# A change to a kernel

A Trainium2 kernel in raw Bass. Each change is traced through the code before it is run; then its result is given, and at the end why.

## The inputs

From the reference program:

~~~python
D_MODEL = 1024
BATCH = 1
SEQ = 512
DEPTH = 1
HEAD_DIM = 64
SWA_Q_HEADS = 8
SWA_KV_HEADS = 2
SWA_GROUP = SWA_Q_HEADS // SWA_KV_HEADS
WINDOW = 128
DIFF_HEADS = 4
DIFF_V_DIM = 2 * HEAD_DIM
SWA_WIDTH = SWA_Q_HEADS * HEAD_DIM
DIFF_WIDTH = DIFF_HEADS * DIFF_V_DIM
MIX_WIDTH = SWA_WIDTH + DIFF_WIDTH
QA_COLS = SWA_Q_HEADS * HEAD_DIM
KA_COLS = SWA_KV_HEADS * HEAD_DIM
VA_COLS = SWA_KV_HEADS * HEAD_DIM
QB_COLS = DIFF_HEADS * 2 * HEAD_DIM
KB_COLS = DIFF_HEADS * 2 * HEAD_DIM
VB_COLS = DIFF_HEADS * DIFF_V_DIM
IN_COLS = QA_COLS + KA_COLS + VA_COLS + QB_COLS + KB_COLS + VB_COLS
IN_SPLITS = (QA_COLS, QA_COLS + KA_COLS, QA_COLS + KA_COLS + VA_COLS,
             QA_COLS + KA_COLS + VA_COLS + QB_COLS,
             QA_COLS + KA_COLS + VA_COLS + QB_COLS + KB_COLS)
Q_BLOCK = 128
D_FF = 4 * D_MODEL
CONV_WIDTH = 3
EPS = 1e-6
N_HEADS = 16
ATTN_WIDTH = N_HEADS * HEAD_DIM
KV_LATENT = 128
IDX_HEADS = 8
IDX_DIM = 64
TOPK_MAX = 256
RNN_WIDTH = 1024
def setup_inputs(seed=0):
    out = dict(first_inputs(seed))
    for name, value in second_inputs(seed + 1).items():
        if name != "x":
            out[name + "_2"] = value
    return out
def setup_inputs(seed=0):
    import zlib
    import numpy as np
    out = dict(_drawn_inputs(seed))
    spreads = {}
    factors = {'diff_lq1': 8.0,
     'conv_b': 2.714,
     'norm_gain_2': 6.655,
     'b_merge_2': 37.799,
     'kv_norm_gain_2': 8.0,
     'idx_ln_gain_2': 8.0,
     'idx_ln_bias_2': 8.0,
     'conv_b_2': 24.26,
     'b_rg_a_2': 64.0,
     'b_rg_x_2': 64.0,
     'final_norm_gain_2': 31.111}
    for name, (base, spread) in spreads.items():
        noise = np.random.default_rng([zlib.crc32(name.encode()), seed]).standard_normal(out[name].shape)
        drawn = base * np.exp(spread * noise) if base else spread * noise
        out[name] = __import__('jax').numpy.asarray(drawn.astype(out[name].dtype))
    for name, factor in factors.items():
        out[name] = (out[name] * factor).astype(out[name].dtype)
    return out
~~~

## The kernel

This version passes the check below. Parts that the changes do not touch are left out, as marked.

~~~python
from contextlib import ExitStack
import concourse.bass as bass
from concourse import mybir
F32 = mybir.dt.float32
F32R = mybir.dt.float32r
I32 = mybir.dt.int32
ALU = mybir.AluOpType
ACT = mybir.ActivationFunctionType
AX_X = mybir.AxisListType.X
P = 128
S = 512
D = 1024
DC = D // P
NB = S // P
# ... lines 15 to 54 left out
def build(nc, panels, xT, cols_in, lamv_in, wi_in, rgw_in, uk_in, uv_in, outT):
    spill = nc.dram_tensor("x2_spill", (P, DC, S), F32, kind="Internal").ap()
    with ExitStack() as ctx:
# ... lines 58 to 73 left out
        PROJ = at("PROJ", [P, 18, S], 96)
# ... lines 75 to 83 left out
        MR = at("MR", [P, S], 194)
        MSQ = at("MSQ", [P, DC, S], 96)
        Y1 = at("Y1", [P, DC, S], 142)
# ... lines 87 to 135 left out
        O512 = at("O512", [P, P], 203)
        O128 = at("O128", [P, P], 203.5)
# ... lines 138 to 142 left out
        PX = ctx.enter_context(nc.psum_tensor("PX", [P, 4, S], F32))
# ... lines 144 to 193 left out
        evac = sem("evac")
        consts = sem("consts")
        act_step = sem("act_step")
        dve_step = sem("dve_step")
        named = {}
        def once(name):
            if name not in named:
                named[name] = sem(name)
            return named[name]
# ... lines 203 to 236 left out
        def _(pool):
# ... lines 238 to 252 left out
            pool.memset(O512[:], 1.0 / 512).then_inc(consts, 1)
            pool.memset(O128[:], 1.0 / 128).then_inc(consts, 1)
# ... lines 255 to 267 left out
        def _(pe):
# ... lines 269 to 351 left out
                        pe.matmul(o, al, wh, start=False, stop=False)
                        mm = pe.matmul(o, ah, wl, start=False, stop=(half == 1 and c == 3))
                    if half == 1 and t < NB - 1:
                        mm.then_inc(once("dn_tile"), 1)
                mm.then_inc(panel_done, 1)
            def turn_back(norm, y, c, tiles):
                for t in tiles:
                    o = BANKS[norm][c][:, t * P:(t + 1) * P]
                    src = y[:, t, c * P:(c + 1) * P]
                    mm = pe.matmul(o, src, DG[:, t, :], start=True, stop=True)
                if NB - 1 in tiles:
                    mm.then_inc(once("tok_turned"), 1)
            def turn_all(norm, y, last_out):
                pe.wait_ge(once("tok_factor"), 4 * TURN[norm] + 2)
                for c in range(4):
                    turn_back(norm, y, c, (0, 1))
                pe.wait_ge(once("tok_factor"), 4 * TURN[norm] + 3)
                for c in range(4):
                    turn_back(norm, y, c, (2,))
                turn_back(norm, y, 4, (0, 1, 2))
                last_out()
                turn_back(norm, y, 5, (0, 1, 2))
                pe.wait_ge(once("tok_factor"), 4 * TURN[norm] + 4)
                for c in range(6):
                    turn_back(norm, y, c, (3,))
            def turn_rest(norm, y, new):
                def chunk_done(c):
                    pe.wait_ge(once(new), c + 1)
                    turn_back(norm, y, 6 + c, range(NB))
                return chunk_done
            pe.wait_ge(consts, 3)
            pe.wait_ge(raw_in[0], 16)
            keep_warm(14)
            gemm_norm("in1", "n1", SQ1, "x1_split")
            def turn_values(t, bank):
                tile = 5 if t == 0 else 13 + t
                for b in range(NB):
                    mm = pe.transpose(PX[:, bank, b * P:(b + 1) * P], PROJ[:, tile, b * P:(b + 1) * P], IDN[:])
                mm.then_inc(once("v_turned"), 1)
            def fill_piece(n):
                k, piece = divmod(n, 8)
                m, quarter = divmod(piece, 4)
                p = FIRST["fill1"][0] + k
                s = p % 2
                if piece == 0:
                    pe.wait_ge(w_lo, p + 1)
                    if k >= 1:
                        pe.wait_ge(evac, p)
                elif piece == 4:
                    pe.wait_ge(once("fill1_out"), k + 1)
                for c in (2 * quarter, 2 * quarter + 1):
                    for w, x in ((WH, XH), (WH, XL), (WL, XH)):
                        mm = pe.matmul(PX[:, 2, :], w[:, s, c, m * P:(m + 1) * P], x[:, c, :],
                                       start=(c == 0 and w is WH and x is XH), stop=(c == DC - 1 and w is WL))
                if piece == 3:
                    mm.then_inc(once("fill1_half"), 1)
                elif piece == 7:
                    mm.then_inc(panel_done, 1)
                elif n in (44, 45):
                    mm.then_inc(once("x1_free"), 1)
            def out_pass(o, p, t, c, c0, xh_first=False):
                s = p % 2
                wh, wl = (w[:, s].rearrange("p a b -> p (a b)")[:, (c - c0) * S:(c - c0 + 1) * S] for w in (WH, WL))
                xh, xl = (x[:, c, t * P:(t + 1) * P] for x in (XH, XL))
                pe.matmul(o, xh, wh, start=(c == c0), stop=False)
                pe.matmul(o, xl, wh, start=False, stop=False)
                return pe.matmul(o, xh, wl, start=False, stop=(c == c0 + 3))
            def low_piece(n):
                t, half = divmod(n, 2)
                p = FIRST["out1"][0] + t // 4
# ... lines 422 to 434 stand in the diff
                p = FIRST["out1"][0] + 2
                if c == 4:
                    pe.wait_ge(w_lo, p + 1)
                    pe.wait_ge(once("att_logits"), 62 if tiles[0] == 0 else 64)
                pe.wait_ge(once("mix_split"), c + 1)
                for t in tiles:
                    mm = out_pass(PG[:, t, :], p, t, c, 4)
                return mm
            def swa_scores(w):
                j, qb = divmod(w, NB)
                if w >= 2:
                    pe.wait_ge(once("att_logits"), 2 * w - 2)
                for m in range(2):
                    rows = slice(m * HD, (m + 1) * HD)
                    keys = slice(max(qb - 1, 0) * P, (qb + 1) * P)
                    mm = pe.matmul(PG[:, 2 * (w % 2) + m, 0:P if qb == 0 else 256], PROJ[rows, j, qb * P:(qb + 1) * P],
                                   PROJ[rows, 4, keys], start=True, stop=True)
                mm.then_inc(once("att_s"), 1)
            def diff_scores(w):
                h, qb = divmod(w - 16, NB)
                if qb == 0:
                    pe.wait_ge(evac, FIRST["fill1"][0] + (1, 3, 5, 6)[h])
                pe.wait_ge(once("att_logits"), 2 * w - 2)
                n = (qb + 1) * P
                for m in range(2):
                    rows = slice(m * HD, (m + 1) * HD)
                    mm = pe.matmul(PG[:, 2 * (w % 2) + m, 0:n], PROJ[rows, 6 + h, qb * P:(qb + 1) * P],
                                   PROJ[rows, 10 + h, 0:n], start=True, stop=True)
                mm.then_inc(once("att_s"), 1)
            def att_turn(w):
                qb = w % NB
                pe.wait_ge(once("att_probs"), w + 1)
                if w >= 1:
                    pe.wait_ge(once("att_copied"), w)
                if w < 16:
                    for m in range(2):
                        for b in range(1 if qb == 0 else 2):
                            to = m * 256 + (P if qb == 0 else b * P)
                            mm = pe.transpose(PX[:, 0, to:to + P], PD[w % 3][:, m, b * P:(b + 1) * P], IDN[:])
                else:
                    for kb in range(qb + 1):
                        mm = pe.transpose(PX[:, 0, kb * P:(kb + 1) * P], PD[w % 3][:, 0, kb * P:(kb + 1) * P], IDN[:])
                mm.then_inc(once("att_turned"), 1)
            def swa_pv(j):
                pe.wait_ge(once("att_copied"), NB * j + NB)
                if j == 0:
                    pe.wait_ge(once("v_copied"), 1)
                else:
                    pe.wait_ge(once("swa_out"), j)
                for kb in range(NB):
                    n = 256 if kb < NB - 1 else P
                    for m in range(2):
                        rows = slice(m * HD, (m + 1) * HD)
                        mm = pe.matmul(PX[rows, 3, kb * P:kb * P + n], VA[:, kb, rows], PTW[:, j % 2, m, kb * 256:kb * 256 + n],
                                       start=(kb == 0), stop=(kb == NB - 1), skip_group_check=True)
                mm.then_inc(once("swa_pv"), 1)
            def mix_sums(k):
                tiles = range(4) if k == 0 else [3 + k]
                if k == 0:
                    pe.wait_ge(consts, 9)
                    pe.wait_ge(once("v_copied"), 5)
                else:
# ... lines 497 to 503 stand in the diff
                pe.wait_ge(once("att_copied"), 16 + NB * h + NB)
                if h == 0:
                    pe.wait_ge(once("swa_out"), 4)
                else:
                    pe.wait_ge(once("diff_out"), h)
                for kb in range(NB):
                    mm = pe.matmul(PX[:, 3, kb * P:], VB[:, h, kb, :], PTD[:, h % 2, kb, kb * P:],
                                   start=(kb == 0), stop=(kb == NB - 1), skip_group_check=True)
                mm.then_inc(once("diff_pv"), 1)
            fill_piece(0)
            fill_piece(1)
            pe.wait_ge(evac, FIRST["in1"][0] + 3)
            swa_scores(0)
            swa_scores(1)
            turn_values(0, 1)
            for w in range(32):
                if w + 2 < 16:
                    swa_scores(w + 2)
                elif w + 2 < 32:
                    diff_scores(w + 2)
                if w < 23:
                    fill_piece(2 * w + 2)
                    fill_piece(2 * w + 3)
                elif w < 31:
                    low_piece(2 * (w - 23))
                    low_piece(2 * (w - 23) + 1)
                else:
                    high_chunk(4, (0, 1))
                att_turn(w)
                if w % NB == 0 and w >= NB:
                    swa_pv(w // NB - 1) if w <= 16 else diff_pv(w // NB - 5)
                if w in (9, 10, 16, 17):
                    t = {9: 1, 10: 2, 16: 3, 17: 4}[w]
                    pe.wait_ge(evac, FIRST["fill1"][0] + (2 if t < 3 else 4))
                    pe.wait_ge(once("v_copied"), t)
                    turn_values(t, 1)
                if w >= 18 and w % NB == 2:
# ... lines 541 to 548 stand in the diff
            pe.wait_ge(w_lo, p + 1)
            for t in range(NB):
                if t == 1:
                    pe.wait_ge(evac, p - 1)
                if t == 3:
                    pe.wait_ge(evac, p)
                o = PX[:, (0, 2, 3)[t], :] if t < 3 else PG[:, 0, :]
                for c in range(4, DC):
                    mm = out_pass(o, p, t, c, 4)
                mm.then_inc(once("y1_tile") if t < 3 else panel_done, 1)
            turn_all("n2", Y4, lambda: pe.wait_ge(evac, FIRST["out1"][0] + 4))
            def unit_turn(pre, src, u, qb, maps):
                pe.wait_ge(once(pre + "_probs"), u + 1)
                if u >= 1:
                    pe.wait_ge(once(pre + "_copied"), u)
                for m in range(maps):
                    for kb in range(qb + 1):
                        mm = pe.transpose(PX[:, m, kb * P:(kb + 1) * P], src[u % 3][:, m, kb * P:(kb + 1) * P], IDN[:])
                mm.then_inc(once(pre + "_turned"), 1)
            gemm_norm("up0", "n3", SQY, "x2_split", chunk_done=turn_rest("n2", Y4, "x2_new"))
            gemm("up1")
            for q, nxt in enumerate(["up2", "up3", None, None]):
                pe.wait_ge(once("a_lo"), 8 * (q + 1))
                for k in range(4):
                    down_panel(q, k)
                if nxt:
                    gemm(nxt)
            turn_all("n4", F4, lambda: pe.wait_ge(evac, FIRST["dn3"][0] + 4))
            def w_idx():
                pe.wait_ge(once("wi_split"), 1)
                for c in range(DC):
                    o = PX[0:8, 0, :]
                    pe.matmul(o, WIH[:, c, :], XH[:, c, :], start=(c == 0), stop=False)
                    pe.matmul(o, WIL[:, c, :], XH[:, c, :], start=False, stop=False)
                    mm = pe.matmul(o, WIH[:, c, :], XL[:, c, :], start=False, stop=(c == DC - 1))
                mm.then_inc(once("wx_ready"), 1)
            def kv_sums():
                pe.wait_ge(evac, FIRST["in2a"][0] + 1)
                pe.matmul(PX[:, 3, :], O128[:], CKV[:, 1, :], start=True, stop=True).then_inc(once("ln_mean"), 1)
                pe.wait_ge(once("kv_sq"), 1)
                pe.matmul(PX[:, 1, :], O128[:], CSQ[:, 0, :], start=True, stop=True).then_inc(once("kv_sum"), 1)
            def ln_sums():
                pe.wait_ge(once("ln_sq"), 1)
                pe.matmul(PX[:, 2, :], O128[:], CSQ[:, 1, :], start=True, stop=True).then_inc(once("ln_sum"), 1)
            def turns():
                pe.wait_ge(once("wxt"), 1)
                pe.wait_ge(once("ln_x"), 1)
                for b in range(NB):
                    mm = pe.transpose(PX[:, 3, b * 8:(b + 1) * 8], WXT[0:8, b * P:(b + 1) * P], IDN[0:8, 0:8])
                mm.then_inc(once("wx_turned"), 1)
            def idx_scores(u):
                qb, j = u // IDX_HEADS + 1, u % IDX_HEADS
                n = (qb + 1) * P
                rows = slice((j % 2) * HD, (j % 2) * HD + HD)
                if u == 0:
                    pe.wait_ge(once("idx_split"), 2)
                if u == 3:
                    pe.wait_ge(once("idx_split"), 3)
                if u >= 4:
                    pe.wait_ge(once("idx_relu"), u - 3)
                qh, ql = (q[rows, j // 2, qb * P:(qb + 1) * P] for q in (QIH, QIL))
                pe.matmul(PX[:, u % 4, 0:n], qh, KIH[rows, 0:n], start=True, stop=False)
                pe.matmul(PX[:, u % 4, 0:n], qh, KIL[rows, 0:n], start=False, stop=False)
                pe.matmul(PX[:, u % 4, 0:n], ql, KIH[rows, 0:n], start=False, stop=True).then_inc(once("idx_s"), 1)
            p0 = FIRST["in2a"][0]
            acc = once("n5_acc")
            one_panel(p0, p0 % 2, ready=(once("x3_split"), 0), chunk_done=turn_rest("n4", F4, "x3_new"))
            one_panel(p0 + 1, (p0 + 1) % 2,
                      quarter_done=lambda: mean_square("n5", [(acc, 1, SQF[:, 0, :]), (acc, 1, SQF[:, 1, :])]))
            kv_sums()
# ... lines 619 to 638 left out
            def filler(u):
# ... lines 640 to 648 left out
                elif piece == 4:
# ... lines 650 to 656 left out
                elif piece == 7:
# ... lines 658 to 729 left out
        def _(act):
# ... lines 731 to 756 left out
            def factor(name, dst, bank=1, count=1):
                if name != "n6":
                    act.preload_act_table_set("natural_log")
                act.wait_ge(once(name + "_sum"), count)
                step_(act.activation(dst, PX[:, bank, :], ACT.Ln, bias=EPST))
                act.wait_ge(act_step, step_.n)
                act.activation(dst, dst, ACT.Exp, scale=-0.5).then_inc(once(name + "_r"), 1)
# ... lines 764 to 783 left out
            def split(name, ready, src, cname=None, dst=XH, tiles=range(DC)):
                for c in tiles:
                    if ready is not None:
                        act.wait_ge(once(ready), c + 1)
                    if cname is None:
                        act.activation(dst[:, c, :], src[:, c, :], ACT.Copy).then_inc(once(name), 1)
                    else:
                        act.activation(dst[:, c, :], src[:, c, :], ACT.Copy, scale=col(cname, c)).then_inc(once(name), 1)
            for k in (1, 3):
                act.dma_start(XT[:, 2 * k:2 * k + 2, :], xT_chunks(k)).then_inc(loaded_x[k], 16)
            hi(0, 0, 0)
            act.wait_ge(loaded_c, 16)
            for k in range(4):
                act.wait_ge(loaded_x[k], 16)
                for c in (2 * k, 2 * k + 1):
                    act.activation(XH[:, c, :], XT[:, c, :], ACT.Copy, scale=col("attn_pre", c)).then_inc(once("x1_hi"), 1)
            hi(1, 1, 0)
            squares("n1", SQ1, XT)
            act.wait_ge(once("lam_dot"), 2)
            act.activation(LDOT, LDOT, ACT.Exp).then_inc(once("lam_exp"), 1)
            act.wait_ge(once("lru_abs"), 1)
            act.activation(SP[:, 8:16], SP[:, 0:8], ACT.Exp, scale=-1.0).then_inc(once("lru_exp"), 1)
            act.wait_ge(once("eps_set"), 1)
            factor("n1", R[:])
            for p in range(3):
                hi_ahead(p)
            def copy_values(t, bank):
                act.wait_ge(once("v_turned"), t + 1)
                dst = VA[:].rearrange("p a b -> p (a b)") if t == 0 else VB[:, t - 1].rearrange("p a b -> p (a b)")
                act.activation(dst, PX[:, bank, :], ACT.Copy).then_inc(once("v_copied"), 1)
            def att_exp(w):
                qb, s = w % NB, w % 3
                n = (qb + 1) * P if w >= 16 else P + 1 if qb == 0 else 257
                act.wait_ge(once("att_logits"), 2 * w + 2)
                for m in range(2):
                    ins = act.activation(PD[s][:, m, 0:n], PD[s][:, m, 0:n], ACT.Exp, bias=NM3[:, 2 * s + m:2 * s + m + 1],
                                         scale=-1.0, accum_out=DEN3[:, 2 * s + m:2 * s + m + 1])
                ins.then_inc(once("att_exp"), 1)
            def att_copy(w):
                qb = w % NB
                b = w // NB % 2
                if qb == 0 and w >= 2 * NB:
                    act.wait_ge(once("swa_pv") if w < 24 else once("diff_pv"), w // NB - 1 if w < 24 else w // NB - 5)
                act.wait_ge(once("att_turned"), w + 1)
                turned = PX[:, 0, :].rearrange("p (a b) -> p a b", b=256)
                if w < 16 and qb == 0:
                    ins = act.activation(PTW[:, b, :, 0:P], turned[:, :, P:256], ACT.Copy)
                elif w < 16:
                    ins = act.activation(PTW[:, b, :, qb * 256 - P:qb * 256 + P], turned, ACT.Copy)
                else:
                    ins = act.activation(PTD[:, b, 0:qb + 1, qb * P:(qb + 1) * P],
                                         PX[:, 0, 0:(qb + 1) * P].rearrange("p (a b) -> p a b", b=P), ACT.Copy)
                ins.then_inc(once("att_copied"), 1)
            def unit_copy(pre, dst, u, qb, maps):
                act.wait_ge(once(pre + "_turned"), u + 1)
                for m in range(maps):
                    ins = act.activation(dst(m, qb), PX[:, m, 0:(qb + 1) * P].rearrange("p (a b) -> p a b", b=P), ACT.Copy)
                ins.then_inc(once(pre + "_copied"), 1)
            def mix_square(k):
                act.wait_ge(once("diff_out") if k else once("swa_out"), k if k else 4)
                for c in range(4) if k == 0 else [3 + k]:
                    act.activation(MSQ[:, c, :], MIX[:, c, :], ACT.Square).then_inc(once("mix_sq"), 1)
            def mix_hi(k, tiles=None):
                for c in tiles or [3 + k]:
                    act.wait_ge(once("mix_y"), c + 1)
                    act.activation(XH[:, c, :], MIX[:, c, :], ACT.Copy).then_inc(once("mix_hi"), 1)
            copy_values(0, 1)
            att_exp(0)
            for w in range(32):
                if w + 1 < 32:
# ... lines 854 to 860 stand in the diff
                if w == 27:
                    hi_ahead(FIRST["out1"][0])
                if w == 31:
# ... lines 864 to 879 stand in the diff
            for t in range(NB):
                if t % 2 == 0:
                    act.wait_ge(*((once("y1_out"), 1) if t == 0 else (evac, FIRST["out1"][0] + 3)))
                half_squares("n2", Y4, t, 0, SQY)
            token_factors("n2", Y4, (evac, FIRST["out1"][0] + 4), SQY, FIRST["out1"][0] + 3)
            split("x2_hi", "x2_new", XT, "ffn_pre")
            squares("n3", SQY, XT)
            factor("n3", R[:])
            def up(q):
                p0 = FIRST[f"up{q}"][0]
                def conv0(c, k, b, p):
                    act.wait_ge(evac, p + 1)
                    for m in range(2):
                        ins = act.activation(C[:, b, m, :], U[:, b, m, :], ACT.Identity,
                                             bias=col("cb", k + 32 * m), scale=col("cw2", k + 32 * m))
                    ins.then_inc(once("conv0"), 1)
                def a_hi(c, n, b):
                    act.wait_ge(once("a_ready"), n)
                    act.activation(AH[:, q % 2, c, :] if isinstance(c, int) else
                                   AH[:, q % 2, bass.ds(c, 1), :].rearrange("p a n -> p (a n)"),
                                   Z[:, b, :], ACT.Copy).then_inc(once("a_hi"), 1)
                def tanh(n, b):
                    act.wait_ge(once("inner"), n)
                    act.activation(Z[:, b, :], Z[:, b, :], ACT.Tanh, scale=0.7978845608028654).then_inc(once("tanh"), 1)
                def panel(i, b, first):
                    p = i * 2 + (p0 + b)
                    c = i * 2 + b
                    n = c + 8 * q
                    act.wait_ge(panel_done, p + 1)
                    hi(None, (p0 + b) % 2, i + (p0 + b + 2) // 2)
                    conv0(c, n, b, p)
                    if not first:
                        a_hi(c - 1, n, 1 - b)
                    tanh(n + 1, b)
                panel(0, 0, True)
                panel(0, 1, False)
                with act.Fori(1, 4) as i:
                    panel(i, 0, False)
                    panel(i, 1, False)
                a_hi(7, 8 * q + 8, 1)
            up(0)
            up(1)
            hi_stage("dn0")
            up(2)
            hi_stage("dn1")
            up(3)
            hi_stage("dn2")
            p0 = FIRST["dn3"][0]
            act.preload_act_table_set("sqrt_and_others")
            for k in range(2):
                hi_ahead(p0 + k)
            for t in range(NB):
                if t % 2 == 0:
                    act.wait_ge(*((once("f_out"), 1) if t == 0 else (evac, p0 + 2)))
                half_squares("n4", F4, t, 0, SQF)
            hi_ahead(p0 + 2)
            token_factors("n4", F4, (evac, p0 + 4), SQF, p0 + 3)
            split("x3_hi", "x3_new", XT, "norm2")
            act.dma_start(WIR[:], wi_in).then_inc(loaded_wi, 16)
            squares("n5", SQF, XT)
            act.dma_start(spill, XT[:]).then_inc(spilled, 16)
            p0 = FIRST["in2a"][0]
            hi_ahead(p0)
            factor("n5", R[:])
            act.wait_ge(loaded_wi, 16)
            act.activation(WIH[:], WIR[:], ACT.Copy).then_inc(once("wi_hi"), 1)
            act.wait_ge(evac, p0 + 1)
            act.activation(CSQ[:, 0, :], CKV[:, 0, :], ACT.Square).then_inc(once("kv_sq"), 1)
            hi_ahead(p0 + 1)
            act.wait_ge(once("ln_x"), 1)
# ... lines 950 to 1087 left out
            for t in range(4):
                hi_ahead(p0 + t)
                split("m_hi", "m_ready", M2, tiles=(2 * t, 2 * t + 1))
# ... lines 1091 to 1093 left out
            factor("n6", R[:])
        @block.vector
        def _(dve):
# ... lines 1097 to 1107 left out
            def split(name, hi_name, src, cname=None, dh=XH, dl=XL, tiles=range(DC)):
                for c in tiles:
# ... lines 1110 to 1184 left out
            for d in (13, 11, 9, 7, 5, 3, 1):
                link(dve.tensor_tensor(SP[:, 16:24], SP[:, 16:24], SP[:, 8:16], ALU.mult))
                link(dve.tensor_scalar(SP[:, 16:24], SP[:, 16:24], 1.0 / d, None, ALU.add))
            link(dve.tensor_tensor(SP[:, 16:24], SP[:, 16:24], SP[:, 0:8], ALU.mult))
            link(dve.tensor_scalar(SP[:, 8:16], lru, -1.0, 0.0, ALU.mult, ALU.max))
            link(dve.scalar_tensor_tensor(out=SP[:, 0:8], in0=SP[:, 16:24], scalar=2.0, in1=SP[:, 8:16],
                                          op0=ALU.mult, op1=ALU.add))
            step_(dve.tensor_scalar(NEG_SP4, SP[:, 0:8], -4.0, None, ALU.mult))
            step_(dve.tensor_scalar(HALF_B, COL[:, COLS["b_rg_a"]:COLS["b_rg_a"] + 16], 0.5, None, ALU.mult))
            step_(dve.tensor_scalar(HALF_M, COL[:, COLS["b_merge"]:COLS["b_merge"] + 16], 0.5, None, ALU.mult))
            link(dve.tensor_scalar(POS_SP4, SP[:, 0:8], 4.0, None, ALU.mult))
            dve.wait_ge(once("n1_r"), 1)
            dve.wait_ge(once("q_scales"), 8)
            for k in range(3):
                dve.wait_ge(panel_done, k + 1)
                if k < 2:
                    for t in range(2):
                        ins = dve.scalar_tensor_tensor(out=PROJ[:, 2 * k + t, :], in0=PG[:, 2 * (k % 2) + t, :],
                                                       scalar=QSC[:, 2 * k + t:2 * k + t + 1], in1=R[:],
                                                       op0=ALU.mult, op1=ALU.mult)
                else:
                    ins = dve.tensor_tensor(two(PROJ, k), psum_of(k), rr(), ALU.mult)
                ins.then_inc(evac, 1)
            def att_logits(w):
                qb, s = w % NB, w % 3
                dve.wait_ge(once("att_s"), w + 1)
                if w >= 3:
                    dve.wait_ge(once("att_turned"), w - 2)
                n = (qb + 1) * P if w >= 16 else P if qb == 0 else 256
                if w < 16:
                    j = w // NB
                    dve.tensor_copy(PD[s][:, :, n:n + 1], NSK[:, 2 * j:2 * j + 2].rearrange("p (a b) -> p a b", b=1))
                for m in range(2):
                    if w < 16:
                        dist, first, slope = NDS[:, 256 - n:], NSK[:, 2 * j + m:2 * j + m + 1], SLOPES_1[PAIR_HEADS[j][m]]
                    else:
                        dist, first, slope = NECF[:, (3 - qb) * P:], 3e38, SLOPES_1[8 + w // NB - 4]
                    dve.tensor_tensor_reduce(out=PD[s][:, m, 0:n], in0=dist, in1=PG[:, 2 * (w % 2) + m, 0:n],
                                             scale=-slope, scalar=first, op0=ALU.add, op1=ALU.min,
                                             accum_out=NM3[:, 2 * s + m:2 * s + m + 1]).then_inc(once("att_logits"), 1)
            def att_probs(w):
                qb, s = w % NB, w % 3
                den = DEN3[:, 2 * s:2 * s + 2]
                dve.wait_ge(once("att_exp"), w + 1)
                link(dve.reciprocal(den, den))
                if w < 16:
                    n = P if qb == 0 else 256
                    for m in range(2):
                        ins = dve.tensor_scalar(PD[s][:, m, 0:n], PD[s][:, m, 0:n], den[:, m:m + 1], None, ALU.mult)
                else:
                    n = (qb + 1) * P
                    link(dve.tensor_scalar(RTL, den[:, 1:2], LAM, None, ALU.mult))
                    link(dve.tensor_scalar(PD[s][:, 1, 0:n], PD[s][:, 1, 0:n], RTL, None, ALU.mult))
                    ins = dve.scalar_tensor_tensor(out=PD[s][:, 0, 0:n], in0=PD[s][:, 0, 0:n], scalar=den[:, 0:1],
                                                   in1=PD[s][:, 1, 0:n], op0=ALU.mult, op1=ALU.subtract)
                ins.then_inc(once("att_probs"), 1)
            def fill1_out(k, m):
                tile = FILL_TILES[k][m]
                if m == 0:
                    dve.wait_ge(once("fill1_half"), k + 1)
                else:
                    dve.wait_ge(panel_done, FIRST["fill1"][0] + k + 1)
                if 6 <= tile < 10:
                    ins = dve.scalar_tensor_tensor(out=PROJ[:, tile, :], in0=PX[:, 2, :], scalar=SCALE / SLOPES_1[2 + tile],
                                                   in1=R[:], op0=ALU.mult, op1=ALU.mult)
                else:
                    ins = dve.tensor_tensor(PROJ[:, tile, :], PX[:, 2, :], R[:], ALU.mult)
                ins.then_inc(evac if m else once("fill1_out"), 1)
            def low_out(t):
                if t % 4 == 3:
# ... lines 1255 to 1261 stand in the diff
                dve.tensor_copy(MIX[:, j, :], PX[:, 3, :]).then_inc(once("swa_out"), 1)
            def mix_scale(k, tiles=None):
                dve.wait_ge(once("mix_r"), k + 1)
                for c in tiles or [3 + k]:
                    dve.scalar_tensor_tensor(out=MIX[:, c, :], in0=MIX[:, c, :],
                                             scalar=col("swa_out", c) if k == 0 else SUBLN,
                                             in1=MR[:], op0=ALU.mult, op1=ALU.mult).then_inc(once("mix_y"), 1)
            def mix_lo(k, tiles=None):
                for c in tiles or [3 + k]:
                    dve.wait_ge(once("mix_hi"), c + 1)
                    dve.tensor_tensor(XL[:, c, :], MIX[:, c, :], XH[:, c, :].bitcast(F32), ALU.subtract)\
                        .then_inc(once("mix_split"), 1)
            def diff_out(h):
                dve.wait_ge(once("diff_pv"), h + 1)
                dve.tensor_copy(MIX[:, 4 + h, :], PX[:, 3, :]).then_inc(once("diff_out"), 1)
            dve.wait_ge(once("distances"), 2)
            att_logits(0)
            att_logits(1)
            att_probs(0)
            for w in range(32):
                if w % 2 == 1 and w <= 23:
# ... lines 1283 to 1304 stand in the diff
            def first_half(norm):
                dve.wait_ge(once("tok_sum"), 8 * TURN[norm] + NB)
                dve.tensor_scalar(MSV, SSA, 1.0 / 1024, EPS, ALU.mult, ALU.add).then_inc(once("tok_half"), 1)
            def token_factor(norm, t):
                r = [RTK[:, 3 * t + k:3 * t + k + 1] for k in range(3)]
                if t == 0:
                    dve.wait_ge(once("tok_half"), TURN[norm] + 1)
                dve.wait_ge(once("tok_sum"), 8 * TURN[norm] + NB + t + 1)
                step_(dve.scalar_tensor_tensor(out=r[2], in0=SSB[:, t:t + 1], scalar=1.0 / 1024, in1=MSV[:, t:t + 1],
                                               op0=ALU.mult, op1=ALU.add))
                dve.wait_ge(once("tok_root"), 4 * TURN[norm] + t + 1)
                link(dve.reciprocal(r[0], MSR[:, t:t + 1]))
                link(dve.scalar_tensor_tensor(out=r[1], in0=r[0], scalar=r[2], in1=r[0], op0=ALU.mult, op1=ALU.mult))
                link(dve.tensor_scalar(r[1], r[1], -0.5, 1.5, ALU.mult, ALU.add))
                dve.tensor_scalar(DG[:, t, :], IDN[:], r[0], r[1], ALU.mult, ALU.mult).then_inc(once("tok_factor"), 1)
            p = FIRST["out1"][0] + 2
            dve.wait_ge(panel_done, p + 1)
            for k in range(2):
                dve.tensor_tensor(Y4[:, 2 * k:2 * k + 2, 0:S], PG[:, 2 * k:2 * k + 2, :], two(Y1, k), ALU.add)\
                    .then_inc(evac if k else once("y1_out"), 1)
            lo_ahead(p)
            for t in range(NB):
                if t < 3:
                    dve.wait_ge(once("y1_tile"), t + 1)
                else:
                    dve.wait_ge(panel_done, p + 2)
                dve.tensor_tensor(Y4[:, t, S:], PX[:, (0, 2, 3)[t], :] if t < 3 else PG[:, 0, :], PROJ[:, 14 + t, :], ALU.add)\
                    .then_inc(once("tok_y") if t < 3 else evac, 1)
                if t == 1:
                    first_half("n2")
                if t in (1, 2):
                    token_factor("n2", t - 1)
            token_factor("n2", 2)
            token_factor("n2", 3)
            def post(norm, cname, new, hi_name, lo_name, gain, ahead):
                for c in range(DC + 1):
                    if c < DC:
                        dve.wait_ge(once("tok_turned"), 8 * TURN[norm] + c + 1)
                        dve.scalar_tensor_tensor(out=XT[:, c, :], in0=BANKS[norm][c], scalar=col(cname, c),
                                                 in1=XT[:, c, :], op0=ALU.mult, op1=ALU.add).then_inc(once(new), 1)
                    if c >= 1:
                        k = c - 1
                        dve.wait_ge(once(hi_name), k + 1)
                        dve.scalar_tensor_tensor(out=XL[:, k, :], in0=XT[:, k, :], scalar=col(gain, k),
                                                 in1=XH[:, k, :].bitcast(F32), op0=ALU.mult, op1=ALU.subtract)\
                            .then_inc(once(lo_name), 1)
                lo_ahead(ahead)
            post("n2", "attn_post", "x2_new", "x2_hi", "x2_split", "ffn_pre", FIRST["out1"][0] + 3)
            add_pairs("n3", SQY, 3)
            dve.wait_ge(once("n3_r"), 1)
            def up(q):
                p0 = FIRST[f"up{q}"][0]
                def one(buf, c):
                    return buf[:, q % 2, c, :] if isinstance(c, int) else \
                        buf[:, q % 2, bass.ds(c, 1), :].rearrange("p a n -> p (a n)")
                def a_mult(n, b):
                    dve.wait_ge(once("tanh"), n)
                    link(dve.scalar_tensor_tensor(out=Z[:, b, :], in0=Z[:, b, :], scalar=1.0, in1=C[:, b, 0, :],
                                                  op0=ALU.add, op1=ALU.mult))
                    dve.scalar_tensor_tensor(out=Z[:, b, :], in0=Z[:, b, :], scalar=0.5, in1=C[:, b, 1, :],
                                             op0=ALU.mult, op1=ALU.mult).then_inc(once("a_ready"), 1)
                def a_lo(c, n, b):
                    dve.wait_ge(once("a_hi"), n)
                    dve.tensor_tensor(one(AL, c), Z[:, b, :], one(AH, c).bitcast(F32), ALU.subtract)\
                        .then_inc(once("a_lo"), 1)
                def panel(i, b, first):
                    p = i * 2 + (p0 + b)
                    c = i * 2 + b
                    n = c + 8 * q
                    dve.wait_ge(panel_done, p + 1)
                    dve.tensor_tensor(U[:, b], psum_of(p0 + b), rr(), ALU.mult).then_inc(evac, 1)
# ... lines 1376 to 1679 left out
            for t in range(4):
# ... lines 1681 to 1688 left out
                if t >= 1:
                    split("m_split", "m_hi", M2, tiles=(2 * t - 2, 2 * t - 1))
            split("m_split", "m_hi", M2, tiles=(6, 7))
# ... lines 1692 to 1764 left out
~~~

## The check

Each version is built for the chip and then run in the instruction-level simulator with its race detector on. The run must end, and the outputs must be finite and agree with the reference within bounds. A version can fail by a data race, a semaphore race, a deadlock, NaN or inf, wrong values, a read of memory that it has not written, or a refusal by the build. The simulator fills memory that was never written with NaN and refuses most reads of bytes that still belong to an earlier tile.

## Change 1, to the kernel above

~~~diff
--- before.py
+++ after.py
@@ -422,13 +422,16 @@
                 if half == 0:
                     if t % 4 == 0:
                         pe.wait_ge(w_lo, p + 1)
+                    if t == 1:
                         pe.wait_ge(evac, p)
-                    else:
-                        pe.wait_ge(once("low_out"), t - t // 4)
+                    elif t == 5:
+                        pe.wait_ge(evac, p)
+                    elif t >= 2:
+                        pe.wait_ge(once("low_out"), t - 1 - (t - 2) // 4)
                 for c in (2 * half, 2 * half + 1):
                     if t == 0:
                         pe.wait_ge(once("mix_split"), c + 1)
-                    mm = out_pass(PX[:, 2, :], p, t % 4, c, 0)
+                    mm = out_pass(PX[:, 1 + t % 2, :], p, t % 4, c, 0)
                 if half == 1:
                     mm.then_inc(panel_done if t % 4 == 3 else once("low_tile"), 1)
             def high_chunk(c, tiles):
@@ -497,7 +500,7 @@
                     pe.wait_ge(once("mix_r"), k)
                 for c in tiles:
                     pe.wait_ge(once("mix_sq"), c + 1)
-                    mm = pe.matmul(PX[:, 1, :], O512[:] if k == 0 else O128[:], MSQ[:, c, :], start=(c == tiles[0]),
+                    mm = pe.matmul(PX[:, 3, :], O512[:] if k == 0 else O128[:], MSQ[:, c, :], start=(c == tiles[0]),
                                    stop=(c == tiles[-1]))
                 mm.then_inc(once("mix_sum"), 1)
             def diff_pv(h):
@@ -541,8 +544,9 @@
                     mix_sums((w - 18) // NB)
             high_chunk(4, (2, 3))
             diff_pv(3)
-            high_chunk(5, range(4))
+            high_chunk(5, (0, 1, 2))
             mix_sums(4)
+            high_chunk(5, (3,))
             high_chunk(6, range(4))
             high_chunk(7, range(4)).then_inc(panel_done, 1)
             p = FIRST["out1"][0] + 3
@@ -854,7 +858,7 @@
                     att_exp(w + 1)
                 if w % NB == 3 and w <= 23:
                     hi_ahead(FIRST["fill1"][0] + w // NB)
-                if w == 22:
+                if w == 21:
                     for n in range(2):
                         act.wait_ge(once("x1_free"), n + 1)
                         mix_hi(0, (2 * n, 2 * n + 1))
@@ -864,16 +868,19 @@
                     hi_ahead(FIRST["out1"][0] + 1)
                 if w >= 17 and w % NB == 1:
                     mix_square((w - 17) // NB)
+                if w == 31:
+                    att_copy(w)
                 if w >= 18 and w % NB == 3:
-                    factor("mix", MR[:], 1, (w - 19) // NB + 1)
+                    factor("mix", MR[:], 3, (w - 19) // NB + 1)
+                if w < 31:
+                    att_copy(w)
                 if w >= 25 and w % NB == 1:
                     mix_hi((w - 21) // NB)
-                att_copy(w)
                 if w in (9, 10, 16, 17):
                     copy_values({9: 1, 10: 2, 16: 3, 17: 4}[w], 1)
+            mix_square(4)
             mix_hi(3)
-            mix_square(4)
-            factor("mix", MR[:], 1, 5)
+            factor("mix", MR[:], 3, 5)
             mix_hi(4)
             hi_ahead(FIRST["out1"][0] + 2)
             act.preload_act_table_set("sqrt_and_others")
@@ -1255,7 +1262,7 @@
                     dve.wait_ge(panel_done, FIRST["out1"][0] + t // 4 + 1)
                 else:
                     dve.wait_ge(once("low_tile"), t + 1 - t // 4)
-                dve.tensor_copy(Y1[:, t, :] if t < 4 else PROJ[:, 10 + t, :], PX[:, 2, :])\
+                dve.tensor_copy(Y1[:, t, :] if t < 4 else PROJ[:, 10 + t, :], PX[:, 1 + t % 2, :])\
                     .then_inc(evac if t % 4 == 3 else once("low_out"), 1)
             def swa_out(j):
                 dve.wait_ge(once("swa_pv"), j + 1)
@@ -1283,22 +1290,24 @@
                     fill1_out(w // 4, 0 if w % 4 == 1 else 1)
                 if w >= 24:
                     low_out(w - 24)
+                if w == 21:
+                    mix_scale(0, (2, 3))
+                if w >= 26 and w % NB == 2:
+                    mix_lo((w - 22) // NB)
                 if w + 2 < 32:
                     att_logits(w + 2)
+                if w == 22:
+                    mix_lo(0, range(4))
                 if w + 1 < 32:
                     att_probs(w + 1)
                 if w % NB == 1 and w >= 5:
                     swa_out(w // NB - 1) if w <= 17 else diff_out(w // NB - 5)
-                if w in (20, 21):
-                    mix_scale(0, (2 * w - 40, 2 * w - 39))
+                if w == 20:
+                    mix_scale(0, (0, 1))
                 if w >= 24 and w % NB == 0:
                     mix_scale((w - 20) // NB)
-                if w == 22:
-                    mix_lo(0, range(4))
-                if w >= 25 and w % NB == 1:
-                    mix_lo((w - 21) // NB)
+            diff_out(3)
             mix_scale(3)
-            diff_out(3)
             mix_lo(3)
             mix_scale(4)
             mix_lo(4)
~~~

### Trace

1. Hunks in order.
 - PE `low_piece`: the output moves from `PX[:, 2, :]` to `PX[:, 1 + t % 2, :]`, with new waits for t = 1, 5 and t >= 2.
 - PE `mix_sums`: the output moves from `PX[:, 1, :]` to `PX[:, 3, :]`.
 - PE tail: `high_chunk(5, ...)` is split around `mix_sums(4)`.
 - ACT: `mix_hi(0, ...)` moves from w = 22 to 21. `factor("mix", ...)` reads bank 3. At w = 31 `att_copy` comes before `factor`, elsewhere after it. `mix_hi` for w >= 25 comes after `att_copy`, and in the tail `mix_square(4)` comes before `mix_hi(3)`.
 - DVE `low_out`: reads `PX[:, 1 + t % 2, :]`.
 - DVE loop: `mix_scale(0)`, `mix_lo(0)` and `mix_lo(k)` shift, and `diff_out(3)` comes before `mix_scale(3)`.

2. Are the two banks of `low_piece` guarded? Let F = `FIRST["out1"][0]`.
 - t = 0 (PE w = 23) writes bank 1 with no `evac` wait. Bank 1's earlier users are `turn_values(1..4, 1)`. `mix_sums(0)` at w = 18 waits `v_copied` 5 on this same queue, so all those copies are done.
 - t = 1 writes bank 2 after `evac` F, when every fill panel has been evacuated.
 - t = 2 (bank 1) waits `low_out` 2-1-0 = 1, which is `low_out(0)`. t = 3 (bank 2) waits 2. t = 4 (bank 1) waits 3, which is `low_out(2)`.
 - t = 5 (bank 2) has p = F+1 and waits `evac` F+1, the increment of `low_out(3)`.
 - t = 6 waits 5-1 = 4, which is `low_out(4)`. t = 7 waits 6-1 = 5, which is `low_out(5)`.
 Each wait names the reader of the same bank two tiles earlier, so the alternation holds. The DVE copy reads one PSUM operand and writes SBUF, which is legal.

3. Does t = 0 still wait for its operands? `w_lo` p+1 remains, and `mix_split` c+1 remains for c = 0..3. `mix_lo(0)` on DVE at w = 22 supplies those four, before PE w = 23 needs them.

4. Does the moved `mix_hi(0, ...)` block at w = 21?
 - It waits `x1_free` 1 and 2, which come from fill pieces 44 and 45 on PE at w = 21, before `att_turn(21)`.
 - Piece 44 waits `fill1_out` 6. DVE supplies that at the top of w = 21, from `fill1_half` 6 (piece 43, PE w = 20).
 - `mix_y` 1 and 2 come from DVE w = 20. `mix_y` 3 and 4 come from DVE w = 21, directly after `fill1_out`.
 - `mix_r` 1 comes from ACT w = 19. ACT issues `att_exp(22)` first in w = 21, so `att_probs(22)` is not starved.
 There is no cycle here.

5. The later shifts. `mix_lo(1)` on DVE w = 26 waits `mix_hi` 5, issued on ACT w = 25 after `att_copy(25)`. That copy needs `att_turned` 26, from PE w = 25, which needs `att_probs` 26 (DVE w = 24) and `low_out` 1 (DVE w = 24). At the tail DVE runs `diff_out(3)`, ACT runs `mix_square(4)`, DVE runs `mix_scale(3)` on `mix_r` 4, and ACT runs `mix_hi(3)`. This also finishes.

6. Is `MR` overwritten while still read? The last `factor` follows `mix_hi(3)`, which waits `mix_y` 7, so `mix_scale(3)` has read `MR`. Likewise `factor` at w = 23 follows the `mix_y` 4 wait at w = 21, and those at 27 and 31 follow `mix_hi(1)` and `mix_hi(2)`. Closed by `act.wait_ge(once("mix_y"), c + 1)`.

7. Bank 3 now alternates between `swa_pv`/`diff_pv` and `mix_sums`. Is each `mix_sums` ordered after the DVE read of the previous product? `mix_sums(0)` waits `mix_sq` 1..4, and `mix_square(0)` waits `swa_out` 4. `mix_sums(1)` at w = 22 waits `mix_sq` 5, and `mix_square(1)` waits `diff_out` 1. `mix_sums(4)` waits `mix_sq` 8, and `mix_square(4)` waits `diff_out` 4. This direction is ordered.

8. Other direction: is each `diff_pv` ordered after the ACT `Ln` that reads the sum in bank 3? `diff_pv(h)` waits only `att_copied` 16+4h+4 and `swa_out` 4 or `diff_out` h.
 - h = 0, PE w = 20: it waits `att_copied` 20, the increment of `att_copy(19)`. On ACT at w = 19 `factor` comes first, and it contains `act.wait_ge(act_step, step_.n)` after the `Ln`. So `att_copy(19)` starts after the read has completed.
 - h = 1, PE w = 24: it waits 24, `att_copy(23)`, after the `factor` of w = 23. Ordered the same way.
 - h = 2, PE w = 28: it waits 28, `att_copy(27)`, after the `factor` of w = 27. Ordered.
 - h = 3, after the loop: it waits `att_copied` 32, the increment of `att_copy(31)`. At w = 31 the new code runs `if w == 31: att_copy(w)` first, then `factor("mix", MR[:], 3, 4)`. The value 32 therefore arrives before the `Ln` is even issued.

9. Does anything else on PE order `diff_pv(3)` after that `Ln`? PE from w = 30: `mix_sums(3)` itself writes bank 3 after `mix_r` 3. At w = 31 come `high_chunk(4, (0, 1))` (`att_logits` 62, `mix_split` 5) and `att_turn(31)` (`att_probs` 32, `att_copied` 31). After the loop comes `high_chunk(4, (2, 3))` (`att_logits` 64, `mix_split` 5), then `diff_pv(3)` with `att_copied` 32 and `diff_out` 3.
 - `mix_split` 5 comes from `mix_lo(1)`, and `diff_out` 3 from `diff_out(2)`. `att_logits` 64 and `att_probs` 32 come from DVE w = 29 and 30. None follows `mix_r` 4.
 - PE first meets `mix_r` 4 in `mix_sums(4)`, which is after `diff_pv(3)`.
 So the matmul with `start=(kb == 0)` into `PX[:, 3, 0:]` and the ACT read of `PX[:, 3, :]` have no order between them.

10. How do they fall in time? One increment of `att_copied` releases PE, and the end of the same instruction frees ACT for `preload_act_table_set("natural_log")` and the `Ln`. `mix_sum` 4 is already there, so both run at about the same moment on bank 3, all partitions. The PSUM page of the Trainium skill says that a TensorE write and a ScalarE read of one bank and quadrant at once raise a collision and are not arbitrated. If the matmul wins, the sum of head 2 is overwritten and the normalisation goes wrong, but the unordered pair is there on any schedule.

11. The remaining place: y1 tile t = 2 writes bank 3 after `high_chunk(7)` has waited `mix_split` 8, which follows `mix_r` 5. That read is ordered. Tile t = 1 writes bank 2 after `evac` F+2, the increment of `low_out(7)`.

12. Weighing. No deadlock, illegal operand or unwritten read was found. The one fault is the unordered write of bank 3 by `diff_pv(3)` against `factor` at w = 31. It is certain, since no semaphore path exists, and the race detector should meet it before any output is compared. The forecast is a data race on PSUM bank 3.

Verdict before the run: it fails with a data race (chance of passing: 4 in 100).

### Result

The version failed with a data race.

~~~text
PsumBankConflict: PSUM bank conflict (core 0): PE WRITE(PX) and the earlier Activation READ(PX) both use PSUM bank 7, partitions 0-31, and nothing orders them: the earlier instruction is Activation instruction #152 and engine PE is only synchronized with Activation instructions through #151.
Prior Instruction I-5751 : ACT Activation wait:S[mix_sum]>=4 out=[dt.float32@MR_67_set:[[512, 128], [1, 512]]] in=[dt.float32@PX_set+1536:[[2048, 128], [1, 512]], dt.float32@SM_129_set+88:[[240, 128], [1, 1]], 1, 0] func=ActivationFunctionType.Ln  update:S[act_step]++1
Current Instruction I-1372 :  PE Matmult wait:S[diff_out]>=3 out=[dt.float32@PX_set+1536:[[2048, 128], [1, 512]]] in=[dt.float32@PTD_65_set+2048:[[4096, 128], [1, 512]], dt.float32@VB_57_set+1536:[[2048, 128], [1, 128]]] start_tensor_calc=True stop_tensor_calc=False tile_size=(128, 128) tile_position=(0, 0) 
~~~

## Trying a fix

Steps 8 to 10 found this: the PE Matmult of I-1372 is `diff_pv(3)`, and Activation #152, I-5751, is the `Ln` after `mix_sum` 4. Bank 7 is `PX` bank 3. `diff_pv` must wait for `mix_r` h + 1, which also keeps the early `att_copy(31)`.

~~~diff
--- before.py
+++ after.py
@@ -506,4 +506,5 @@
             def diff_pv(h):
                 pe.wait_ge(once("att_copied"), 16 + NB * h + NB)
+                pe.wait_ge(once("mix_r"), h + 1)
                 if h == 0:
                     pe.wait_ge(once("swa_out"), 4)
~~~

The `Exp` that raises `mix_r` to h + 1 follows ACT's wait for the `Ln`, so every `diff_pv` comes after that read. No cycle appears: `mix_r` 4 needs `mix_sum` 4 from PE w = 30, and for h = 0 to 2 the factor already precedes the awaited `att_copy`. A second fault behind the first, in the shifted split or output banks, is the remaining risk; none was found in the printed lines. Chance of passing: 90 in 100.

The patched version passed the check.

The run confirms that with `mix_r` h + 1 awaited in `diff_pv`, nothing the check tests fails; the patched version was not run on a chip. The fault is cured. The cause's "must wait" is too strong: h = 0 to 2 were ordered already, and `factor` before `att_copy` at w = 31 would serve too. Given up is any overlap of `diff_pv(3)` with that factor's `Exp`; the early copy alone no longer releases it.

## Why change 1 failed

The deciding rule is on the PSUM page of the Trainium skill: two engines on one bank and quadrant need an order between them. The original was protected twice: the sums lay in bank 1, which `diff_pv` does not write, and at w = 31 the factor came before the copy. A chip would be harmed if the two accesses overlapped: that page says such accesses are not arbitrated and give wrong data (not run).

The trace in hindsight. Steps 8 and 9 decided it and hold: h = 3 is the one trip on which the awaited copy precedes the `Ln`, and PE meets no other order. Step 2 leaves `turn_values(0, 1)` and the bank 1 read of `factor("n1", R[:])` out of bank 1's earlier users; the same `v_copied` 5 covers both, since ACT finishes that `Ln` before `copy_values(0, 1)`. Step 9's list leaves out the `w_lo` wait of `high_chunk(4, ...)`, whose producer is not fully printed; the message settles it, since PE is ordered only through Activation #151. Step 10's timing estimate and overwritten sum remain not run. The patched version passed, so the check showed no second fault.

To carry over. When a change moves an accumulation into a PSUM bank another matmul uses, or reorders the reader's engine, check for each trip that some wait passed by the next writer's engine can be met only after that read has completed, especially on the trip given a special order.
